# A change to a kernel

A Trainium2 kernel in raw Bass. Each change is traced through the code before it is run; then its result is given, and at the end why.

## The inputs

From the reference program:

~~~python
D_MODEL = 1024
BATCH = 1
SEQ = 512
DEPTH = 1
HEAD_DIM = 64
DIL_CONFIGS = ((128, 1), (512, 4), (2048, 16))
N_DIL_GROUPS = 3
DIL_HEADS = 4
DIL_WIDTH = DIL_HEADS * HEAD_DIM
MOBA_HEADS = 8
MOBA_WIDTH = MOBA_HEADS * HEAD_DIM
MOBA_BLOCK = 256
MOBA_TOPK = 3
MOBA_QCHUNK = 16
RMS_EPS = 1e-6
NEG_INF = -1e30
SPLIT_SIZES = (N_DIL_GROUPS * 3 * DIL_WIDTH, DIL_WIDTH, 3 * MOBA_WIDTH, MOBA_WIDTH, D_MODEL, D_MODEL)
IN_COLS = N_DIL_GROUPS * 3 * DIL_WIDTH + DIL_WIDTH + 4 * MOBA_WIDTH + 2 * D_MODEL
kernel_name = 'hybrid_dilated_moba_gated'
_drawn_inputs = setup_inputs
def setup_inputs(seed: int = 0) -> dict:
    key = jax.random.key(seed)
    ks = jax.random.split(key, 8)
    x = jax.random.normal(ks[0], (BATCH, SEQ, D_MODEL), jnp.float32)
    norm_g = 1.0 + 0.05 * jax.random.normal(ks[1], (DEPTH, D_MODEL), jnp.float32)
    w_in = jax.random.normal(ks[2], (DEPTH, D_MODEL, IN_COLS), jnp.float32) * D_MODEL ** -0.5
    b_merge = 0.1 * jax.random.normal(ks[3], (DEPTH, 2 * D_MODEL), jnp.float32)
    w_pa = jax.random.normal(ks[4], (DEPTH, DIL_WIDTH, D_MODEL), jnp.float32) * DIL_WIDTH ** -0.5
    w_pb = jax.random.normal(ks[5], (DEPTH, MOBA_WIDTH, D_MODEL), jnp.float32) * MOBA_WIDTH ** -0.5
    w_out = jax.random.normal(ks[6], (DEPTH, D_MODEL, D_MODEL), jnp.float32) * D_MODEL ** -0.5
    final_g = 1.0 + 0.05 * jax.random.normal(ks[7], (D_MODEL,), jnp.float32)
    return {'x': x, 'norm_g': norm_g, 'w_in': w_in, 'b_merge': b_merge,
            'w_pa': w_pa, 'w_pb': w_pb, 'w_out': w_out, 'final_g': final_g}
def setup_inputs(seed=0):
    import zlib
    import numpy as np
    out = dict(_drawn_inputs(seed))
    spreads = {}
    factors = {'norm_g': 3.942, 'b_merge': 8.0}
    for name, (base, spread) in spreads.items():
        noise = np.random.default_rng([zlib.crc32(name.encode()), seed]).standard_normal(out[name].shape)
        drawn = base * np.exp(spread * noise) if base else spread * noise
        out[name] = jnp.asarray(drawn.astype(out[name].dtype))
    for name, factor in factors.items():
        out[name] = (out[name] * factor).astype(out[name].dtype)
    return out
~~~

## The kernel

This version passes the check below. Parts that the changes do not touch are left out, as marked.

~~~python
from contextlib import ExitStack
import concourse.bass as bass
from concourse import mybir
import numpy as np
F32 = mybir.dt.float32
F32R = mybir.dt.float32r
I32 = mybir.dt.int32
ALU = mybir.AluOpType
ACT = mybir.ActivationFunctionType
AX = mybir.AxisListType
P = 128
SEQ = 512
D = 1024
TT = SEQ // P
KT_D = D // P
HD = 64
HU = 4
UW = HU * HD
EPS = 1e-6
BIG = 1e32
# ... lines 21 to 26 stand in the diff
DIL = [1, 4, 16]
C_A = NDIL * 3 * UW
# ... lines 29 to 37 left out
for u, kind in enumerate(UNITS):
# ... lines 39 to 50 left out
OPS = []
for kind, c in PARTS:
# ... lines 53 to 58 left out
for part in PARTS:
# ... lines 60 to 64 left out
for kind, c in LOADS[len(CHUNKS):]:
# ... lines 66 to 72 left out
for m in reversed(range(len(SPLITS))):
# ... lines 74 to 76 left out
    elif item[1] < 2:
# ... lines 78 to 80 left out
assert all(DUE[a] <= DUE[b] for a, b in zip(SPLITS, SPLITS[1:]))
def first_due(q):
# ... lines 83 to 89 stand in the diff
NWS = len(W_PLACES)
NWB = 5
# ... lines 92 to 94 left out
NRAW = 3
# ... lines 96 to 102 left out
LOAD_OF = {item: n for n, item in enumerate(LOADS)}
def step_kind(n):
    return CHUNKS[n // 2][0]
# ... lines 106 to 113 left out
def pbank(n):
    return n % 2
# ... lines 116 to 122 left out
    return sum(1 for m in range(n) if in_residues(m))
def taken_count(n):
    return sum(1 for m in range(n + 1)
               if m % 2 == n % 2 and not stacks(m) and not in_residues(m))
# ... lines 127 to 145 left out
    for i, (at, n) in enumerate(prow(kind)):
# ... lines 147 to 152 left out
    T_KEYS.append((sum(n for _, n in T_KEYS), max(SEQ - P * _kt, 256)))
# ... lines 154 to 169 left out
HEADS = []
# ... lines 171 to 173 left out
    x.n, x.unit, x.kind = h, h // HU, UNITS[h // HU]
    x.local, x.pair, x.part = h % HU, (h % HU) // 2, HD * (h % 2)
    x.fills, x.rows, x.blocks, x.minima = fills(x.kind), prow(x.kind), blocks(x.kind), minima(x.kind)
    x.s0, x.m0, x.t0 = _s, _m, _t
# ... lines 178 to 184 left out
assert TURN_BANK.index(2) % 2 == 0
# ... lines 186 to 188 left out
    return 6 * (h // HU + 1) + h % HU
# ... lines 190 to 201 stand in the diff
def gated_in(slot):
    return [n for n, g in enumerate(GATED) if g[0] == slot]
# ... lines 204 to 209 stand in the diff
        def sb(name, shape, dt, stack=top):
            return stack.enter_context(nc.sbuf_tensor(name, shape, dt))
        def sem(name):
            return top.enter_context(nc.semaphore(name))
        raw = sb("raw", [P, NRAW, KT_D * 256], F32)
        wstack = ExitStack()
# ... lines 216 to 224 left out
        o_dil = sb("o_dil", [P, NDIL, TT, UW], F32, ostack)
        with ExitStack() as stack:
            V_odd = sb("V_odd", [P, TT, UW], F32, stack)
# ... lines 228 to 240 left out
        ident = sb("ident", [P, P], F32)
# ... lines 242 to 265 left out
        astack = ExitStack()
# ... lines 267 to 269 left out
        with ExitStack() as stack:
            V_even = sb("V_even", [P, TT, UW], F32, stack)
            with ExitStack() as inner:
                fold_one = sb("fold_one", [P, 4, 256], F32, inner)
            ws_fifth = sb("ws_fifth", [P, 2, 512], F32R, stack)
        V_split_even = sb("V_split_even", [P, TT, HU, 2, HD], F32R, astack)
# ... lines 276 to 282 stand in the diff
            third_full = sb("third_full", [P, 512], F32, stack)
            third_parts = sb("third_parts", [P, 2, 512], F32R, stack)
        pT_hi = sb("pT_hi", [P, T_WIDE], F32R, astack)
        pT_lo = sb("pT_lo", [P, T_WIDE], F32R, astack)
        o_lows = sb("o_lows", [HD, SEQ], F32, astack)
        o_full = sb("o_full", [P, 4, SEQ], F32, astack)
        zf = sb("zf", [P, 6, SEQ], F32, astack)
        dil_T = sb("dil_T", [P, 2, SEQ], F32, astack)
# ... lines 291 to 293 left out
        gdif = sb("gdif", [P, NDIL * TT, NDIL, HU], F32, astack)
        gexp = sb("gexp", [P, NDIL * TT, NDIL, HU], F32, astack)
        gsum = sb("gsum", [P, NDIL * TT, NDIL, HU], F32, astack)
        gtot = sb("gtot", [P, NDIL * TT, HU], F32, astack)
        grec = sb("grec", [P, NDIL * TT, HU], F32, astack)
        coef = sb("coef", [P, NDIL * TT, HU], F32, astack)
        fmin = sb("fmin", [P, 2 * HU, TT], F32, astack)
        fsum = sb("fsum", [P, 2 * HU, TT], F32, astack)
# ... lines 302 to 308 stand in the diff
        t_two = sb("t_two", [P, 4, 2, 512], F32R)
        with ExitStack() as stack:
            gate_first = sb("gate_first", [P, 4, SEQ], F32, stack)
        merged_first = sb("merged_first", [P, 4, SEQ], F32R)
# ... lines 313 to 321 left out
        ps = top.enter_context(nc.psum_tensor("ps", [P, 8, 512], F32))
        def ybank(d):
            return TB if d == ND - 1 else SB
        SB, TB, PVB, MB = 2, 4, 6, 7
        TURN_BANKS = [TB, TB + 1, MB]
# ... lines 327 to 354 left out
        folds_out = [sem(f"folds_out{i}") for i in range(4)]
        wq_in = [sem(f"wq_in{i}") for i in range(2)]
        ws_ready = sem("ws_ready")
        ws_hi = sem("ws_hi")
# ... lines 359 to 364 stand in the diff
        third_out = [sem(f"third_out{i}") for i in range(2)]
# ... lines 366 to 391 left out
        folded_hi = sem("folded_hi")
        folded_lo = sem("folded_lo")
# ... lines 394 to 405 left out
        proj_taken = [sem(f"proj_taken{b}") for b in range(2)]
# ... lines 407 to 412 left out
        misc_taken = sem("misc_taken")
# ... lines 414 to 417 left out
        turned = sem("turned")
        turn_taken = [sem(f"turn_taken{b}") for b in range(3)]
        valued = sem("valued")
        v_split_hi = sem("v_split_hi")
        turned_hi = sem("turned_hi")
        frec_ready = sem("frec_ready")
        normed = sem("normed")
        o_lows_ready = sem("o_lows_ready")
        values_taken = sem("values_taken")
# ... lines 427 to 432 left out
        gexp_ready = sem("gexp_ready")
        coef_ready = sem("coef_ready")
        o_scaled = sem("o_scaled")
# ... lines 436 to 497 left out
        def fold_full(n):
            return fold_two[:, :, :] if n % 2 else fold_one[:, :, :]
# ... lines 500 to 551 left out
        def residue_order(kind, t):
            return t if kind in (BAND, FULL) else t.rearrange("p (i r) -> p r i", r=TT)
        def residue_major(kind, t):
            return t if kind in (BAND, FULL) else t.rearrange("p (r i) -> p r i", r=TT)
        def nmin(h, i, n=1):
            if h.unit < NDIL:
                return stats[:, i:i + n, 8 * h.unit + h.local]
            return fmin[:, h.n - NDIL * HU, i:i + n]
        def row_sum(h, i):
# ... lines 561 to 570 stand in the diff
        def halves(e):
            return slice(HD * e, HD * e + HD), slice(HD - HD * e, 2 * HD - HD * e)
        def before_in_place(n):
            last = HEADS[HU * (n // 6 - 1) + 2 * (n % 2) + 1]
            return last.s0 + len(last.fills)
        def turn_taken_wait(eng, fill):
            b = TURN_BANK[fill]
            eng.wait_ge(turn_taken[b], bank_turns(b, fill + 1))
# ... lines 579 to 589 left out
        def _(sp):
            for i in range(TT):
                sp.dma_start(xs[:, i, :], x_t[:, i, :]).then_inc(x_in[i], 16)
            def place_values(u):
                V = V_odd if u % 2 else V_even
# ... lines 595 to 604 left out
                    heads = KTs[:, 2 * j + e, :, :].bitcast(F32)
                    sp.dma_start(heads[other, :, :], heads[same, :, :]).then_inc(k_copied[j], 16)
# ... lines 607 to 613 stand in the diff
                    sp.wait_ge(folds_out[k], 16)
                else:
# ... lines 616 to 621 stand in the diff
            def load_fold(m):
                sp.dma_start(folded[:, m, :, :, :].rearrange("p e k c -> p (e k c)").bitcast(F32),
                             folds_dram[:, m, :]).then_inc(folds_in[m], 16)
            for n, (k, c) in enumerate(LOADS):
# ... lines 626 to 636 left out
                slot, s = raw[:, n % NRAW, :], raw_in[n % NRAW]
# ... lines 638 to 646 left out
                elif k == "y":
                    at = P * c
                    dst = slot[:, 0:6 * P].rearrange("p (k c) -> p k c", k=6)
                    sp.dma_start(dst[:, 0:2, :], w_pa_t[:, :, at:at + P]).then_inc(s, 16)
                    sp.dma_start(dst[:, 2:6, :], w_pb_t[:, :, at:at + P]).then_inc(s, 16)
                else:
                    dst = slot.rearrange("p (k c) -> p k c", k=KT_D)
                    if n == 0:
                        at = CHUNKS[c][1]
                        sp.dma_start(dst[:, :, 0:P], w_in_t[:, :, at:at + P]).then_inc(first_half_in[0], 16)
                        sp.dma_start(dst[:, :, P:256], w_in_t[:, :, at + P:at + 256]).then_inc(first_half_in[1], 16)
# ... lines 658 to 669 stand in the diff
                    sp.wait_ge(scored, _s)
                    for m in (1, 0, 2):
                        load_fold(m)
                if (k, c) == ("r", 0):
                    sp.wait_ge(valued, NH)
                    load_fold(3)
            sp.wait_ge(masked, _s)
            sp.dma_start(fg[:, :], final_g.partition_broadcast(P)).then_inc(fg_in, 16)
# ... lines 678 to 696 left out
        def _(pool):
# ... lines 698 to 728 left out
            link(nc.gpsimd.affine_select(out=d_quad[:], in_=d_quad[:], compare_op=ALU.is_ge, fill=BIG, base=0,
# ... lines 730 to 735 stand in the diff
            pool.wait_ge(first_half_in[0], 16)
            nc.gpsimd.tensor_copy(hi[:, low_k, :], src[:, low_k, :]).then_inc(first_hi, 1)
            pool.wait_ge(first_hi, 1)
            nc.gpsimd.tensor_tensor(lo[:, low_k, :], src[:, low_k, :], hi[:, low_k, :].bitcast(F32),
                                    ALU.subtract).then_inc(first_lo, 1)
            nc.gpsimd.tensor_copy(hi[:, high_k, :], src[:, high_k, :]).then_inc(hi_ready, 1)
            pool.wait_ge(hi_ready, 1)
            nc.gpsimd.tensor_tensor(lo[:, high_k, :], src[:, high_k, :], hi[:, high_k, :].bitcast(F32),
                                    ALU.subtract).then_inc(lo_ready, 1)
            pool.wait_ge(first_half_in[1], 16)
            src, kt = raw_half(1)
            nc.gpsimd.tensor_copy(ring(w_hi, 1, kt), src).then_inc(hi_ready, 1)
            def normalise(h):
                pool.wait_ge(frec_ready, h.n - NDIL * HU + 1)
                for i, (at, n) in enumerate(h.rows):
                    row = probs[:, h.n % 2, at:at + n]
                    nc.gpsimd.tensor_tensor(row, row, frec[:, h.n - NDIL * HU, i:i + 1].broadcast_to([P, n]),
# ... lines 753 to 758 stand in the diff
                nc.gpsimd.tensor_tensor(o, o, c.unsqueeze(2).broadcast_to([P, TT * HU, HD]),
# ... lines 760 to 766 stand in the diff
                if item[0] == "wo":
                    k = item[1]
                    nc.gpsimd.tensor_tensor(wo("lo", k), raw_out(k), wo("hi", k).bitcast(F32),
                                            ALU.subtract).then_inc(lo_ready, 1)
# ... lines 771 to 773 left out
                nc.gpsimd.tensor_tensor(slot_of(w_lo, o), op_source(item), slot_of(w_hi, o).bitcast(F32),
                                        ALU.subtract).then_inc(lo_ready, 1)
            def third_sum(k):
                pool.wait_ge(wq_in[k % 2], 16 * (k // 2 + 1))
# ... lines 778 to 784 stand in the diff
                pool.wait_ge(third_hi, k + 1)
                hi, lo = (third_place(k)[:, e, :] for e in range(2))
                nc.gpsimd.tensor_tensor(lo, third_full[:, :], hi.bitcast(F32), ALU.subtract).then_inc(third_lo, 1)
            def add_to(dst, src, done):
                nc.gpsimd.tensor_tensor(dst, dst, src, ALU.add).then_inc(done, 1)
            def weigh(i, e, done):
                cols = res(i)[:, 512 * e:512 * e + 512]
                nc.gpsimd.tensor_tensor(cols, cols, fg[:, 512 * e:512 * e + 512], ALU.mult).then_inc(done, 1)
# ... lines 793 to 836 left out
        def _(pe):
# ... lines 838 to 867 left out
            def step_pieces(n):
# ... lines 869 to 891 left out
                def value_rows(i, ks):
                    t = 2 * (n % 2) + i
                    for k in ks:
# ... lines 895 to 899 left out
                        last = pe.matmul(o, hh, wl, start=False, stop=(k == KT_D - 1))
                    if i == 1 and ks[-1] == KT_D - 1:
                        last.then_inc(projected, 1)
# ... lines 903 to 906 left out
                first = pieces[0]
# ... lines 908 to 922 stand in the diff
                if f == 0:
                    pe.wait_ge(k_copied[h.pair], 32 * (h.unit + 1))
                    pe.wait_ge(stacked, q_stacks_before(q_step) + h.local % 2 + 1)
# ... lines 926 to 928 left out
                for i, at, k0, nk in h.fills[f][2]:
                    rows = slice(P * i, P * i + P)
                    if h.kind in RESIDUE:
                        last = pe.matmul(bank[:, at:at + 2 * nk].rearrange("p (a c) -> p a c", a=2),
# ... lines 933 to 958 left out
            def values(h):
# ... lines 960 to 965 left out
                else:
                    for j in range(2):
                        proj_taken_wait(pe, unit_step(h.unit, "v", j))
                if h.kind == FULL:
                    if h.n == NDIL * HU:
                        pe.wait_ge(zeros_ready, 2)
                    for kt, (at, n) in enumerate(T_KEYS):
                        for t in (pT_hi, pT_lo):
                            last = pe.matmul(ps[:, PVB, SEQ - n:SEQ],
                                             split_values(h.unit)[:, kt, h.local, :, :].rearrange("p a c -> p (a c)"),
                                             t[:, at:at + n], start=(kt == 0 and t is pT_hi),
# ... lines 977 to 982 stand in the diff
                    for b, kt in mine:
                        last = pe.matmul(ps[:, PVB, HD * i:HD * i + HD], probsT[:, P * b:P * b + P],
                                         V[:, kt, HD * h.local:HD * h.local + HD],
                                         start=((b, kt) == mine[0]), stop=((b, kt) == mine[-1]))
                last.then_inc(valued, 1)
            for s in range(NS):
                score, turn = [], []
                if s in SCORES:
                    h = HEADS[SCORES[s]]
                    score = [lambda h=h, f=f: scores(h, f) for f in range(len(h.fills))]
                if s in TURNS:
# ... lines 994 to 1000 stand in the diff
                if score:
# ... lines 1002 to 1004 left out
                for i, piece in enumerate(pieces):
# ... lines 1006 to 1011 left out
            def product(o):
                _, q, p = OPS[o]
# ... lines 1014 to 1118 left out
        def _(act):
# ... lines 1120 to 1128 left out
            def split_high(item):
# ... lines 1130 to 1132 left out
                if item[0] == "wo":
# ... lines 1134 to 1141 left out
                    nc.scalar.copy(wo("hi", m), raw_out(m)).then_inc(hi_ready, 1)
# ... lines 1143 to 1145 left out
                o = OP_OF[item]
                slot_free_wait(act, o)
# ... lines 1148 to 1159 stand in the diff
                nc.scalar.copy(ws_place(j)[:, 0, :], ps[:, MB, :]).then_inc(ws_hi, 1)
            def ws_store(j):
                act.wait_ge(ws_lo, j + 1)
                act.dma_start(wsums_dram[:, W_KEPT[j % 3], j // 3, :, :].rearrange("p e c -> p (e c)"),
                              ws_place(j).rearrange("p e c -> p (e c)").bitcast(F32)
                              ).then_inc(ws_out[j % NWB], 16)
            def third_high(k):
                act.wait_ge(third_ready, k + 1)
                if k > 1:
# ... lines 1169 to 1174 stand in the diff
                act.dma_start(wsums_dram[:, 2, k, :, :].rearrange("p e c -> p (e c)"),
                              third_place(k).rearrange("p e c -> p (e c)").bitcast(F32)
                              ).then_inc(third_out[k % 2], 16)
# ... lines 1178 to 1219 left out
            def take_step(n):
# ... lines 1221 to 1223 left out
                if kind in ("k", "q", "v"):
# ... lines 1225 to 1227 left out
                    if kind in "kq":
                        for e in range(2):
                            same, _ = halves(e)
                            dst = KTs[same, 2 * j + e, 0, :] if kind == "k" else QTs[same, 2 * j + e, :]
                            nc.scalar.activation(residue_major(UNITS[u], dst), residue_order(UNITS[u], src[same, :]),
# ... lines 1233 to 1246 stand in the diff
                                           src).then_inc(v_rows_ready, 1)
                elif kind == "z":
                    act.wait_ge(projected, n + 1)
                    nc.scalar.activation(zf[:, n - NZ0, :], src, ACT.Tanh, scale=0.5).then_inc(z_tanh, 1)
                elif kind in ("ra", "rb"):
                    act.wait_ge(projected, n + 1)
                    b = kind == "rb"
                    act.wait_ge(turned, _t)
                    nc.scalar.activation(gate(b, 0, j), src, ACT.Tanh, scale=0.5,
                                         bias=hbias[:, 8 * b + j:8 * b + j + 1]).then_inc(proj_taken[pbank(n)], 1)
            def take_turns(h):
                for f in range(h.tfills):
                    if h.kind == FULL:
                        act.wait_ge(turned, h.t0 + f + 1)
                        act.wait_ge(valued, h.n)
# ... lines 1262 to 1264 left out
                        src, dst = ps[:, TURN_BANKS[f], 0:n], turned_columns(pT_hi, f)
# ... lines 1266 to 1271 stand in the diff
                            act.wait_ge(valued, h.n)
                        n = P * len(h.blocks[4 * f:4 * f + 4])
                        nc.scalar.copy(probsT[:, 512 * f:512 * f + n],
                                       ps[:, TB, 0:n]).then_inc(turn_taken[0], 1)
            def exps(h, between):
                for i, (at, n) in enumerate(h.rows):
# ... lines 1278 to 1282 left out
                    if i == 1:
# ... lines 1284 to 1292 stand in the diff
                act.wait_ge(exp_ready, TT * HU * (g + 1))
                cols = slice(8 * g, 8 * g + 8)
                act.dma_start(by_position(g)[:, :, cols], stats[:, :, cols]).then_inc(stats_out, 16)
            def load_stats():
                act.wait_ge(stats_out, 16 * NDIL)
                for g in range(NDIL):
                    dst = stats3[:, TT * g:TT * g + TT, :, :].rearrange("p n g c -> p n (g c)")
                    act.dma_start(dst, by_position(g)).then_inc(stats_in, 16)
# ... lines 1301 to 1315 left out
            for s in range(NS):
# ... lines 1317 to 1338 left out
                for n in gated_in(s - 2):
                    _, w, c = GATED[n]
                    if n == 0:
                        act.wait_ge(misc_ready, len(MISC))
                    if w == "a":
                        act.wait_ge(dil_gated, c + 1)
                    else:
# ... lines 1346 to 1352 stand in the diff
                    take_o_lows(HEADS[VALUES[s]])
                if s in TURNS:
                    take_turns(HEADS[TURNS[s]])
                if s == COEF - 1:
# ... lines 1357 to 1427 left out
        def _(dve):
# ... lines 1429 to 1470 left out
            def stack_parts(n):
                unit = UNITS[n // 6]
                for e in range(2):
# ... lines 1474 to 1476 left out
                    if step_kind(n) == "q":
                        hi, lo = (residue_major(unit, QTs[rows, 2 * (n % 2) + e, :]) for rows in (same, other))
                        nc.vector.scalar_tensor_tensor(out=lo, in0=src, scalar=HD ** -0.5,
                                                       in1=hi.bitcast(F32), op0=ALU.mult,
                                                       op1=ALU.subtract).then_inc(stacked, 1)
                    else:
                        hi, lo = (residue_major(unit, KTs[same, 2 * (n % 2) + e, part, :]) for part in range(2))
                        nc.vector.tensor_tensor(lo, src, hi.bitcast(F32), ALU.subtract).then_inc(k_low, 1)
            def take_step(n):
# ... lines 1486 to 1492 stand in the diff
                                            hi.bitcast(F32), ALU.subtract).then_inc(proj_taken[pbank(n)], 1)
                elif kind == "z":
                    z = zf[:, n - NZ0, :]
# ... lines 1496 to 1512 stand in the diff
            def gate_moba(c):
                dve.wait_ge(values_taken, NDIL * HU + 2 * c + 2)
                proj_taken_wait(dve, NZ0 + 2 + c)
                z = zf[:, 2 + c, :]
                nc.vector.tensor_tensor(z, o_full[:, c, :], z, ALU.mult).then_inc(moba_gated, 1)
# ... lines 1518 to 1521 left out
            def gated_lows(n):
                _, w, c = GATED[n]
                t = c if w == "a" else 2 + c
                dve.wait_ge(gated_hi, n + 1)
                nc.vector.tensor_tensor(gat_lo[:, t, :], zf[:, t, :], gat_hi[:, t, :].bitcast(F32),
                                        ALU.subtract).then_inc(gated_lo, 1)
# ... lines 1528 to 1534 stand in the diff
                            src = src.rearrange("p (a c) -> p a c", a=2)
# ... lines 1536 to 1541 stand in the diff
                            dve.wait_ge(valued, h.n)
                        n = P * len(h.blocks[4 * f:4 * f + 4])
                        nc.vector.tensor_copy(probsT[:, 512 * f:512 * f + n],
                                              ps[:, TB + 1, 0:n]).then_inc(turn_taken[1], 1)
            def mask_fill(h, f):
                lo, hi, _ = h.fills[f]
                dve.wait_ge(scored, h.s0 + f + 1)
                if h.n >= 2 and f == 0:
                    last = HEADS[h.n - 2]
                    dve.wait_ge(turned, last.t0 + last.tfills)
                at = pfill(h.kind, f)
                dst = probs[:, h.n % 2, at + lo:at + hi]
                if h.kind in RESIDUE:
                    dist = (d_quad if h.kind == QUAD else d_hex)[:, :].unsqueeze(1).broadcast_to([P, 2, P])
                    dst = dst.rearrange("p (i c) -> p i c", i=2)
# ... lines 1557 to 1574 left out
            def softmax_in(h, between):
                k = 0
                for f in range(len(h.fills)):
                    mask_fill(h, f)
                    if f == min(1, len(h.fills) - 1):
                        between()
                    while k < len(h.minima) and h.minima[k][2] < f:
                        min_rows(h, k)
                        k += 1
                while k < len(h.minima):
# ... lines 1585 to 1597 stand in the diff
                dve.wait_ge(stats_in, 16 * NDIL)
                m = [stats3[:, :, g, 0:HU] for g in range(NDIL)]
                link(nc.vector.tensor_tensor(gmin[:], m[0], m[1], ALU.min))
                link(nc.vector.tensor_tensor(gmin[:], gmin[:], m[2], ALU.min))
                nc.vector.tensor_tensor(gdif[:], gmin[:].unsqueeze(2).broadcast_to([P, NDIL * TT, NDIL, HU]),
                                        stats3[:, :, :, 0:HU], ALU.subtract).then_inc(gdif_ready, 1)
            def coef_end():
                dve.wait_ge(gexp_ready, 1)
                link(nc.vector.tensor_tensor(gsum[:], gexp[:], stats3[:, :, :, HU:2 * HU], ALU.mult))
                link(nc.vector.tensor_tensor(gtot[:], gsum[:, :, 0, :], gsum[:, :, 1, :], ALU.add))
                link(nc.vector.tensor_tensor(gtot[:], gtot[:], gsum[:, :, 2, :], ALU.add))
# ... lines 1609 to 1616 stand in the diff
                dve.wait_ge(consumed, OP_OF[("y", d, 1)] + 1)
                if c == 0:
# ... lines 1619 to 1629 left out
                nc.vector.tensor_tensor(merged_part("lo", d), ps[:, ybank(d), :], merged_part("hi", d).bitcast(F32),
                                        ALU.subtract).then_inc(mrg_lo_ready, 1)
# ... lines 1632 to 1677 left out
            def fold(n):
# ... lines 1679 to 1693 left out
                elif n == 2:
                    dve.wait_ge(folded_lo, 1)
                    add(hi[0], hi[2], ALU.subtract, 1)
                    add(out, lo[0], ALU.add, 2)
                    add(out, lo[2], ALU.subtract, 3)
                else:
                    dve.wait_ge(folded_lo, 2)
# ... lines 1701 to 1707 stand in the diff
                _, q, p = OPS[o]
# ... lines 1709 to 1788 left out
                nc.vector.tensor_tensor(ms_part(n, "lo", c), ms_bank(n, c), ms_part(n, "hi", c).bitcast(F32),
                                        ALU.subtract).then_inc(ms_lo, 1)
# ... lines 1791 to 1795 left out
            for s in range(NS):
# ... lines 1797 to 1800 left out
                for n in gated_in(s - 1):
                    _, w, c = GATED[n]
                    (gate_dilated if w == "a" else gate_moba)(c)
# ... lines 1804 to 1813 stand in the diff
                    coef_end()
                if s in VALUES:
                    take_values(HEADS[VALUES[s]])
                if s in SCORES and HEADS[SCORES[s]].kind == FULL:
                    recips(HEADS[SCORES[s]])
# ... lines 1819 to 1947 left out
~~~

## The check

Each version is built for the chip and then run in the instruction-level simulator with its race detector on. The run must end, and the outputs must be finite and agree with the reference within bounds. A version can fail by a data race, a semaphore race, a deadlock, NaN or inf, wrong values, a read of memory that it has not written, or a refusal by the build. The simulator fills memory that was never written with NaN and refuses most reads of bytes that still belong to an earlier tile.

## Change 1, to the kernel above

~~~diff
--- before.py
+++ after.py
@@ -21,6 +21,7 @@
 BAND, QUAD, HEX, FULL = range(4)
 UNITS = [BAND, QUAD, HEX, FULL, FULL]
 RESIDUE = (QUAD, HEX)
+SPLIT = (BAND, FULL)
 NU = len(UNITS)
 NH = NU * HU
 NDIL = 3
@@ -83,7 +84,9 @@
     return OP_OF[("r", q, 0)] - AHEAD
 FOLD_SLOTS = [2, 3, 4, 10]
 FOLD_COUNT = [0, 3, 5, 8, 10]
-FOLD_STORES = [7, 8, 9, 9]
+FOLD_STORES = [6, 7, 8, 9]
+EARLY_AT = [0, 1, 2, 2]
+COEF_LOAD = 18
 W_PLACES = [(12, 1), (13, 1), (14, 1), (15, 1), (16, 0), (16, 1), (17, 1), (18, 1), (19, 1), (20, 1), (21, 1), (22, 0)]
 W_END = (22, 1)
 W_KEPT = [0, 1, 3]
@@ -190,12 +193,10 @@
 SCORES = {scores_slot(h): h for h in range(NH)}
 TURNS = {scores_slot(h) + 1: h for h in range(NH)}
 VALUES = {scores_slot(h) + 2: h for h in range(NH)}
-MISC = []
 COEF = scores_slot(NDIL * HU - 1) + 2
 COEF_END = COEF + 5
-SCALED = [COEF + 6, COEF + 6, COEF + 7]
-NTURN = 2
-MISC += [(COEF + 7 + 2 * g + c, (c, g)) for g in range(NTURN) for c in range(2)]
+SCALED = [COEF + 8, COEF + 6, COEF + 7]
+MISC = [(COEF_END + 1, "coef")] + [(COEF + 9 + c, c) for c in range(2)]
 LAST_MISC = scores_slot(NH - 1) + 2
 GATED = [(LAST_MISC, "a", 0), (LAST_MISC, "b", 0), (LAST_MISC, "b", 1),
          (LAST_MISC + 1, "a", 1), (LAST_MISC + 1, "b", 2), (LAST_MISC + 1, "b", 3)]
@@ -204,6 +205,7 @@
 def hybrid_layer_program(nc, x, norm_g, w_in, b_merge, w_pa, w_pb, w_out, final_g, out):
     stats_dram = nc.dram_tensor("stats_by_position", (SEQ, NDIL * 8), F32, kind="Internal").ap()
     folds_dram = nc.dram_tensor("folds", (P, 4, 2048), F32, kind="Internal").ap()
+    coef_dram = nc.dram_tensor("coef_by_head", (2, 2, SEQ), F32, kind="Internal").ap()
     wsums_dram = nc.dram_tensor("output_weight_sums", (P, 4, 4, 2, 512), F32, kind="Internal").ap()
     top = ExitStack()
     with top:
@@ -276,7 +278,10 @@
         with ExitStack() as stack:
             probsT = sb("probsT", [P, 7 * P], F32, stack)
             early = ExitStack()
-            folded_early = sb("folded_early", [P, 4, 2, 4, 256], F32R, early)
+            folded_early = sb("folded_early", [P, 3, 2, 4, 256], F32R, early)
+            band_hi = sb("band_hi", [P, 8 * P], F32R, early)
+            band_lo = sb("band_lo", [P, 8 * P], F32R, early)
+            band_lows = sb("band_lows", [HD, SEQ], F32, early)
             early.close()
             wq_raw = sb("wq_raw", [P, 2, 2, D], F32, stack)
             ws_parts = sb("ws_parts", [P, 3, 2, 512], F32R, stack)
@@ -302,7 +307,9 @@
         frec = sb("frec", [P, 2 * HU, TT], F32, astack)
         with ExitStack() as stack:
             V_rows = sb("V_rows", [P, TT, UW], F32, stack)
-        third_again = sb("third_again", [P, 2, 512], F32R, astack)
+        with ExitStack() as stack:
+            third_again = sb("third_again", [P, 2, 512], F32R, stack)
+        coef_rows = sb("coef_rows", [P, 2, SEQ], F32, astack)
         astack.close()
         hstack.close()
         t_three = sb("t_three", [P, 4, 2, 512], F32R)
@@ -359,6 +366,9 @@
         ws_lo = sem("ws_lo")
         ws_out = [sem(f"ws_out{i}") for i in range(NWB)]
         zeros_ready = sem("zeros_ready")
+        band_zeros = sem("band_zeros")
+        coef_out = sem("coef_out")
+        coef_in = sem("coef_in")
         third_ready = sem("third_ready")
         third_hi = sem("third_hi")
         third_lo = sem("third_lo")
@@ -561,10 +571,18 @@
             if h.unit < NDIL:
                 return stats[:, i, 8 * h.unit + HU + h.local:8 * h.unit + HU + h.local + 1]
             return fsum[:, h.n - NDIL * HU, i:i + 1]
+        BAND_PIECES = [[(0, 512, 0)], [(0, 256, 512), (256, P, 896)]]
+        BAND_HIGHS = 3 * HU
+        def band_out(c):
+            return o_dil[:, BAND, :, :].rearrange("p t c -> p (t c)")[:, SEQ * c:SEQ * c + SEQ]
+        def coef_turned():
+            return gdif[0:TT * HU, :, :, :].rearrange("p n g h -> p (n g h)")[:, 0:P]
+        def lows_count(h):
+            return h.n + 1 if h.kind == BAND else h.n - NDIL * HU + HU + 1
         def split_values(u):
             return V_split_odd if u % 2 else V_split_even
         def v_steps_before(n):
-            return sum(1 for m in range(n) if step_kind(m) == "v" and UNITS[m // 6] == FULL)
+            return sum(1 for m in range(n) if step_kind(m) == "v" and UNITS[m // 6] in SPLIT)
         def turned_columns(t, f):
             t = t[:, T_FILL * f:T_FILL * f + T_FILL]
             return t if f < 2 else t.rearrange("p (a b c) -> p a b c", a=2, b=2)[:, :, 0, :]
@@ -607,7 +625,7 @@
             def store_fold(m):
                 sp.wait_ge(folded_lo, m + 1)
                 sp.dma_start(folds_dram[:, m, :],
-                             folded_early[:, m, :, :, :].rearrange("p e k c -> p (e k c)").bitcast(F32)
+                             folded_early[:, EARLY_AT[m], :, :, :].rearrange("p e k c -> p (e k c)").bitcast(F32)
                              ).then_inc(folds_out[m], 16)
             def load_output_weights(k):
                 if k < 2:
@@ -616,6 +634,16 @@
                     sp.wait_ge(ws_ready, 3 * (k - 1))
                     sp.wait_ge(third_ready, k - 1)
                 sp.dma_start(wq_raw[:, k % 2, :, :], w_out_t[:, :, k, :]).then_inc(wq_in[k % 2], 16)
+            def place_coef():
+                sp.wait_ge(misc_taken, 1)
+                rows = coef_dram.rearrange("c e (t s) -> (c e t) s", t=TT)
+                sp.dma_start(rows, coef_turned()).then_inc(coef_out, 16)
+                sp.wait_ge(coef_out, 16)
+                sp.wait_ge(third_out[1], 32)
+                for c in range(2):
+                    for e in range(2):
+                        sp.dma_start(coef_rows[HD * e:HD * e + HD, c, :],
+                                     coef_dram[c, e, :].partition_broadcast(HD)).then_inc(coef_in, 16)
             def load_sum(n, t):
                 sp.dma_start(t[:, :, :, :].rearrange("p k e c -> p (k e c)").bitcast(F32),
                              wsums_dram[:, n, :, :, :].rearrange("p k e c -> p (k e c)")).then_inc(t_in[n], 16)
@@ -658,12 +686,14 @@
                     else:
                         at = CHUNKS[c][1] if k == "w" else (C_RA, C_RB)[SEVEN[c][0]] + 256 * SEVEN[c][1]
                         sp.dma_start(dst, w_in_t[:, :, at:at + 256]).then_inc(s, 16)
-                if n in FOLD_STORES:
+                if n in FOLD_STORES[:3]:
                     store_fold(FOLD_STORES.index(n))
                 if n in W_LOADS:
                     load_output_weights(W_LOADS.index(n))
                 if n == FOLD_STORES[3]:
                     store_fold(3)
+                if n == COEF_LOAD:
+                    place_coef()
                 if n == len(CHUNKS) - 1:
                     for m in range(4):
                         sp.wait_ge(folds_out[m], 16)
@@ -730,6 +760,8 @@
                                          pattern=[[-1, P]], channel_multiplier=1))
             nc.gpsimd.iota(d_hex[:].bitcast(I32), [[-1, P]], base=0, channel_multiplier=1).then_inc(consts_ready, 1)
             pool.wait_ge(consts_ready, 2)
+            for t in (band_hi, band_lo):
+                nc.gpsimd.tensor_scalar(t[:, 6 * P:7 * P], ident[:], 0.0, None, ALU.mult).then_inc(band_zeros, 1)
             src, kt = raw_half(0)
             hi, lo = ring(w_hi, 0, kt), ring(w_lo, 0, kt)
             low_k, high_k = slice(0, FIRST_K), slice(FIRST_K, KT_D)
@@ -753,6 +785,13 @@
                                             ALU.mult).then_inc(normed, 1)
             def scale_group(g):
                 pool.wait_ge(values_taken, HU * (g + 1))
+                if g == BAND:
+                    pool.wait_ge(coef_in, 64)
+                    out_rows = o_dil[:, BAND, :, :].rearrange("p t c -> p (t c)")
+                    nc.gpsimd.tensor_tensor(dil_T[:, :, :].rearrange("p c s -> p (c s)"), out_rows,
+                                            coef_rows[:, :, :].rearrange("p c s -> p (c s)"),
+                                            ALU.mult).then_inc(o_scaled, 1)
+                    return
                 pool.wait_ge(coef_ready, NDIL)
                 o = o_dil[:, g, :, :].rearrange("p t (h c) -> p (t h) c", c=HD)
                 c = coef[:, TT * g:TT * g + TT, :].rearrange("p t h -> p (t h)")
@@ -760,7 +799,7 @@
                                         ALU.mult).then_inc(o_scaled, 1)
             def add_residue_groups():
                 quad, hexa = (o_dil[:, g, :, :].rearrange("p t c -> p (t c)") for g in (QUAD, HEX))
-                pool.wait_ge(o_scaled, NDIL)
+                pool.wait_ge(o_scaled, NDIL - 1)
                 nc.gpsimd.tensor_tensor(quad, quad, hexa, ALU.add).then_inc(o_scaled, 1)
             def split_low(item):
                 pool.wait_ge(hi_ready, split_count(item))
@@ -778,7 +817,7 @@
                 if k:
                     pool.wait_ge(third_lo, k)
                 else:
-                    pool.wait_ge(folds_out[3], 16)
+                    pool.wait_ge(valued, HU)
                 nc.gpsimd.tensor_tensor(third_full[:, :], wq(k, 1, 1), wq(k, 0, 1),
                                         ALU.subtract).then_inc(third_ready, 1)
             def third_low(k):
@@ -908,15 +947,21 @@
                 pieces[0] = lambda: (start(), first())
                 return pieces
             misc_begun, third_begun = [0], [0]
-            def turn_misc(m, c, g):
+            def turn_misc(m, at):
                 if m:
                     pe.wait_ge(misc_taken, m)
                 if third_begun[0]:
                     pe.wait_ge(turn_taken[2], third_begun[0])
                 misc_begun[0] += 1
-                pe.wait_ge(o_scaled, 1 if g == BAND else NDIL + 1)
-                for t in range(TT):
-                    last = pe.transpose(ps[:, MB, P * t:P * t + P], o_dil[:, g, t, P * c:P * c + P], ident[:, :])
+                if at == "coef":
+                    pe.wait_ge(coef_ready, 1)
+                    last = pe.transpose(ps[0:TT * HU, MB, 0:P], coef[:, 0:TT, :].rearrange("p a b -> p (a b)"),
+                                        ident[:, :])
+                else:
+                    pe.wait_ge(o_scaled, NDIL)
+                    for t in range(TT):
+                        last = pe.transpose(ps[:, MB, P * t:P * t + P], o_dil[:, QUAD, t, P * at:P * at + P],
+                                            ident[:, :])
                 last.then_inc(misc_ready, 1)
             def scores(h, f):
                 q_step = unit_step(h.unit, "q", h.pair)
@@ -977,6 +1022,18 @@
                                              stop=(kt == TT - 1 and t is pT_lo))
                     last.then_inc(valued, 1)
                     return
+                if h.kind == BAND:
+                    if h.n == 0:
+                        pe.wait_ge(band_zeros, 2)
+                    for kt in (0, 2, 1, 3):
+                        at = P * min(kt, TT - 2)
+                        for t in (band_hi, band_lo):
+                            last = pe.matmul(ps[:, PVB, at:at + 2 * P],
+                                             split_values(h.unit)[:, kt, h.local, :, :].rearrange("p a c -> p (a c)"),
+                                             t[:, 2 * P * kt:2 * P * kt + 2 * P], start=(kt == 0 and t is band_hi),
+                                             stop=(kt == TT - 1 and t is band_lo))
+                    last.then_inc(valued, 1)
+                    return
                 V = V_odd if h.unit % 2 else V_even
                 for i in range(TT):
                     mine = [(b, kt) for b, (q, kt, _) in enumerate(h.blocks) if q == i]
@@ -994,7 +1051,7 @@
                     h = HEADS[TURNS[s]]
                     turn = [lambda h=h, f=f: turns(h, f) for f in range(h.tfills)]
                 between = score[:2]
-                misc = [lambda m=m, at=at: turn_misc(m, *at) for m, (slot, at) in enumerate(MISC) if slot == s]
+                misc = [lambda m=m, at=at: turn_misc(m, at) for m, (slot, at) in enumerate(MISC) if slot == s]
                 value = [lambda: values(HEADS[VALUES[s]])] if s in VALUES else []
                 between += misc + value if score else [lambda: None] * 3 * len(value) + value + misc
                 between += score[2:] + turn
@@ -1148,12 +1205,15 @@
                 nc.scalar.copy(slot_of(w_hi, o), op_source(item)).then_inc(hi_ready, 1)
             def fold_high(n):
                 act.wait_ge(folded_full, FOLD_COUNT[n + 1])
-                nc.scalar.copy(folded_early[:, n, 0, :, :], fold_full(n)).then_inc(folded_hi, 1)
+                if n == 3:
+                    act.wait_ge(folds_out[2], 16)
+                nc.scalar.copy(folded_early[:, EARLY_AT[n], 0, :, :], fold_full(n)).then_inc(folded_hi, 1)
             def ws_high(j):
                 if j == 0:
                     act.wait_ge(folded_lo, 4)
-                elif 2 <= j < NWB:
-                    act.wait_ge(folds_out[2 + (j == 4)], 16)
+                    act.wait_ge(valued, HU)
+                elif j == 2:
+                    act.wait_ge(folds_out[3], 16)
                 elif j >= NWB:
                     act.wait_ge(ws_out[j % NWB], 16 * (j // NWB))
                 act.wait_ge(ws_ready, j + 1)
@@ -1169,6 +1229,8 @@
                     act.wait_ge(third_out[k % 2], 16 * (k // 2))
                 elif k:
                     act.wait_ge(v_placed, 16 * TT * 2)
+                else:
+                    act.wait_ge(values_taken, HU)
                 nc.scalar.copy(third_place(k)[:, 0, :], third_full[:, :]).then_inc(third_hi, 1)
             def third_store(k):
                 act.wait_ge(third_lo, k + 1)
@@ -1233,14 +1295,13 @@
                                                  ACT.Copy,
                                                  scale=HD ** -0.5 if kind == "q" else 1.0).then_inc(split_hi, 1)
                     else:
-                        if UNITS[u] == FULL:
-                            act.wait_ge(valued, HU * (u - 1))
+                        if UNITS[u] in SPLIT:
+                            if u:
+                                act.wait_ge(valued, HU * (u - 1))
+                            elif j:
+                                act.wait_ge(folded_lo, 3)
                             nc.scalar.copy(split_values(u)[:, 2 * j:2 * j + 2, :, 0, :],
                                            src.rearrange("p (t h c) -> p t h c", t=2, h=HU)).then_inc(v_split_hi, 1)
-                        elif UNITS[u] == BAND:
-                            V = V_odd if u % 2 else V_even
-                            nc.scalar.copy(V[:, 2 * j:2 * j + 2, :].rearrange("p t c -> p (t c)"),
-                                           src).then_inc(proj_taken[pbank(n)], 1)
                         else:
                             act.wait_ge(v_placed, 16 * TT * (u - 1))
                             nc.scalar.copy(V_rows[:, 2 * j:2 * j + 2, :].rearrange("p t c -> p (t c)"),
@@ -1266,6 +1327,13 @@
                         if f == 2:
                             src = src.rearrange("p (a c) -> p a c", a=2)
                         nc.scalar.copy(dst, src).then_inc(turned_hi, 1)
+                    elif h.kind == BAND:
+                        act.wait_ge(turned, h.t0 + f + 1)
+                        if h.n:
+                            act.wait_ge(valued, h.n)
+                        for at, n, to in BAND_PIECES[f]:
+                            nc.scalar.copy(band_hi[:, to:to + n],
+                                           ps[:, TURN_BANKS[f], at:at + n]).then_inc(turned_hi, 1)
                     elif (h.t0 + f) % 2 == 0:
                         act.wait_ge(turned, h.t0 + f + 1)
                         if h.n:
@@ -1284,9 +1352,9 @@
                         between()
             def take_o_lows(h):
                 act.wait_ge(valued, h.n + 1)
-                if h.n > NDIL * HU:
+                if h.n:
                     act.wait_ge(values_taken, h.n)
-                nc.scalar.copy(o_lows[:, :], ps[HD:2 * HD, PVB, :]).then_inc(o_lows_ready, 1)
+                nc.scalar.copy(band_lows[:, :] if h.kind == BAND else o_lows[:, :], ps[HD:2 * HD, PVB, :]).then_inc(o_lows_ready, 1)
             def by_position(g):
                 return stats_dram.rearrange("(n p) c -> p n c" if DIL[g] == 1 else "(p n) c -> p n c", p=P)
             def store_stats(g):
@@ -1346,7 +1414,7 @@
                         act.wait_ge(moba_gated, c + 1)
                     t = c if w == "a" else 2 + c
                     nc.scalar.copy(gat_hi[:, t, :], zf[:, t, :]).then_inc(gated_hi, 1)
-                lows_due = s in VALUES and HEADS[VALUES[s]].kind == FULL
+                lows_due = s in VALUES and HEADS[VALUES[s]].kind in SPLIT
                 if s in SCORES:
                     exps(HEADS[SCORES[s]], lambda: lows_due and take_o_lows(HEADS[VALUES[s]]))
                 elif lows_due:
@@ -1486,7 +1554,7 @@
                 kind, u, j = step_kind(n), n // 6, n % 2
                 if kind in "kq":
                     stack_parts(n)
-                elif kind == "v" and UNITS[u] == FULL:
+                elif kind == "v" and UNITS[u] in SPLIT:
                     dve.wait_ge(v_split_hi, v_steps_before(n) + 1)
                     hi, lo = (split_values(u)[:, 2 * j:2 * j + 2, :, part, :] for part in range(2))
                     nc.vector.tensor_tensor(lo, ps[:, pbank(n), :].rearrange("p (t h c) -> p t h c", t=2, h=HU),
@@ -1496,17 +1564,18 @@
                     dve.wait_ge(z_tanh, n - NZ0 + 1)
                     nc.vector.scalar_tensor_tensor(out=z, in0=z, scalar=1.0, in1=ps[:, pbank(n), :],
                                                    op0=ALU.add, op1=ALU.mult).then_inc(proj_taken[pbank(n)], 1)
-            def take_misc(m, c, g):
+            def take_misc(m, at):
                 dve.wait_ge(misc_ready, m + 1)
-                src, acc = ps[:, MB, :], dil_T[:, c, :]
-                if g == 0:
-                    nc.vector.tensor_copy(acc, src).then_inc(misc_taken, 1)
+                if at == "coef":
+                    dve.wait_ge(gexp_ready, 1)
+                    nc.vector.tensor_copy(coef_turned(), ps[0:TT * HU, MB, 0:P]).then_inc(misc_taken, 1)
                 else:
-                    dve.wait_ge(misc_taken, m)
-                    acc = residue_order(g, acc)
-                    nc.vector.tensor_tensor(acc, residue_major(g, src), acc, ALU.add).then_inc(misc_taken, 1)
+                    dve.wait_ge(o_scaled, NDIL + 1)
+                    acc = residue_order(QUAD, dil_T[:, at, :])
+                    nc.vector.tensor_tensor(acc, residue_major(QUAD, ps[:, MB, :]), acc,
+                                            ALU.add).then_inc(misc_taken, 1)
             def gate_dilated(c):
-                m = [at for _, at in MISC].index((c, NTURN - 1))
+                m = [at for _, at in MISC].index(c)
                 dve.wait_ge(misc_taken, m + 1)
                 proj_taken_wait(dve, NZ0 + c)
                 nc.vector.tensor_tensor(zf[:, c, :], dil_T[:, c, :], zf[:, c, :], ALU.mult).then_inc(dil_gated, 1)
@@ -1528,7 +1597,7 @@
             def take_turns(h):
                 for f in range(h.tfills):
                     if h.kind == FULL:
-                        dve.wait_ge(turned_hi, 3 * (h.n - NDIL * HU) + f + 1)
+                        dve.wait_ge(turned_hi, BAND_HIGHS + 3 * (h.n - NDIL * HU) + f + 1)
                         n = P * len(h.blocks[4 * f:4 * f + 4])
                         src = ps[:, TURN_BANKS[f], 0:n]
                         if f == 2:
@@ -1536,6 +1605,12 @@
                         nc.vector.tensor_tensor(turned_columns(pT_lo, f), src,
                                                 turned_columns(pT_hi, f).bitcast(F32),
                                                 ALU.subtract).then_inc(turn_taken[f], 1)
+                    elif h.kind == BAND:
+                        dve.wait_ge(turned_hi, 3 * h.n + 2 * f + 1)
+                        for at, n, to in BAND_PIECES[f]:
+                            low = nc.vector.tensor_tensor(band_lo[:, to:to + n], ps[:, TURN_BANKS[f], at:at + n],
+                                                          band_hi[:, to:to + n].bitcast(F32), ALU.subtract)
+                        low.then_inc(turn_taken[f], 1)
                     elif (h.t0 + f) % 2 == 1:
                         dve.wait_ge(turned, h.t0 + f + 1)
                         if h.n:
@@ -1585,13 +1660,17 @@
                     min_rows(h, k)
                     k += 1
             def take_values(h):
-                if h.unit < NDIL:
+                if h.kind == BAND:
+                    dve.wait_ge(o_lows_ready, lows_count(h))
+                    nc.vector.tensor_tensor(band_out(h.pair)[h.part:h.part + HD, :], ps[0:HD, PVB, :],
+                                            band_lows[:, :], ALU.add).then_inc(values_taken, 1)
+                elif h.unit < NDIL:
                     dve.wait_ge(valued, h.n + 1)
                     nc.vector.tensor_copy(o_dil[:, h.unit, :, HD * h.local:HD * h.local + HD],
                                           ps[:, PVB, 0:UW].rearrange("p (t c) -> p t c", t=TT)
                                           ).then_inc(values_taken, 1)
                 else:
-                    dve.wait_ge(o_lows_ready, h.n - NDIL * HU + 1)
+                    dve.wait_ge(o_lows_ready, lows_count(h))
                     dst = o_full[h.part:h.part + HD, (h.n - NDIL * HU) // 2, :]
                     nc.vector.tensor_tensor(dst, ps[0:HD, PVB, :], o_lows[:, :], ALU.add).then_inc(values_taken, 1)
             def coef_begin():
@@ -1609,8 +1688,10 @@
                 link(nc.vector.reciprocal(grec[:], gtot[:]))
                 for g in range(NDIL):
                     r = slice(TT * g, TT * g + TT)
-                    nc.vector.tensor_tensor(coef[:, r, :], gexp[:, r, g, :], grec[:, r, :],
-                                            ALU.mult).then_inc(coef_ready, 1)
+                    dst = coef[:, r, :]
+                    if g == BAND:
+                        dst = dst.rearrange("p a b -> p (a b)").rearrange("p (h t) -> p t h", h=HU)
+                    nc.vector.tensor_tensor(dst, gexp[:, r, g, :], grec[:, r, :], ALU.mult).then_inc(coef_ready, 1)
             def merge(d):
                 c, j = d // 2, d % 2
                 ga, gb_ = (gate(b, c, j) for b in range(2))
@@ -1701,7 +1782,7 @@
                     add(hi[1], out, ALU.subtract, 1)
                     add(out, lo[1], ALU.add, 2)
             def fold_low(n):
-                hi, lo = (folded_early[:, n, e, :, :] for e in range(2))
+                hi, lo = (folded_early[:, EARLY_AT[n], e, :, :] for e in range(2))
                 dve.wait_ge(folded_hi, n + 1)
                 nc.vector.tensor_tensor(lo, fold_full(n), hi.bitcast(F32), ALU.subtract).then_inc(folded_lo, 1)
             def combine(o):
@@ -1804,10 +1885,10 @@
                 misc = [(m, at) for m, (slot, at) in enumerate(MISC) if slot == s]
                 weight_sums((s, 0))
                 if s in SCORES:
-                    softmax_in(HEADS[SCORES[s]], lambda: [take_misc(m, *at) for m, at in misc])
+                    softmax_in(HEADS[SCORES[s]], lambda: [take_misc(m, at) for m, at in misc])
                 else:
                     for m, at in misc:
-                        take_misc(m, *at)
+                        take_misc(m, at)
                 if s == COEF:
                     coef_begin()
                 if s == COEF_END:
~~~

### Trace

**1. Hunks, in order.**
- Constants: `SPLIT`, `FOLD_STORES` [6,7,8,9], `EARLY_AT`, `COEF_LOAD` 18.
- Slots: `SCALED` and `MISC` are renumbered.
- Memory: `coef_dram` is new. `folded_early` drops to 3 slots, and `band_hi`, `band_lo`, `band_lows` join it. `third_again` is now scoped, and `coef_rows` goes over it.
- Semaphores `band_zeros`, `coef_out`, `coef_in`, then helper functions.
- SP: fold stores move earlier; `place_coef`.
- Pool: zeros, BAND scaling, two altered waits.
- PE: coefficient transpose, BAND values matmuls.
- ACT: fold, ws, third, V split, turns, lows.
- DVE: V lows, misc, turns, values, coefficient layout, fold lows.

**2. Space.** After `probsT`, early holds 24 + 4 + 4 + 2 = 34 KiB per partition. The other occupant is `wq_raw` 16 + `ws_parts` 12 + `third_full` 2 + `third_parts` 4 = 34 KiB. They are equal, so nothing grows there. `coef_rows` is 2·512·4 = 4 KiB, the size of `V_rows` and `third_again`.

**3. Who shares bytes with the band tiles?** Relative to early: fold slots at 0, 8, 16 KiB; `band_hi` 24–28, `band_lo` 28–32, `band_lows` 32–34. `ws_parts[2]` is 24–28, `third_full` 28–30, `third_parts` 30–34.
- `third_full` is first written after `pool.wait_ge(valued, HU)`, when the last BAND matmul has read `band_lo`.
- `third_parts` also covers `band_lows`; `third_high(0)` has `act.wait_ge(values_taken, HU)`, after DVE's last read of it.
- ACT's `ws_high(0)` waits `valued, HU`, and later ws copies follow it in ACT's queue.

**4. Fold slot 2, used twice.** `fold_high(3)` overwrites fold 2's bytes after `folds_out[2]` reaches 16, and DVE's low follows `folded_hi`. `ws_parts[0]` and `[1]` occupy 16–24, now holding fold 3. Could j=0 or 1 land there? `ws_place` is left out, but the old waits gave j=2 and 3 the fold 2 condition and j=4 the fold 3 condition, which matches `ws_parts` 0, 1, 2 for j=2, 3, 4. The new `elif j == 2` waits `folds_out[3]` and covers these.

**5. V split for unit 0.** `V_split_even` is 8 KiB: t=0,1 lie on `V_even`, t=2,3 on `fold_one` and `ws_fifth`. The j=1 copy waits `folded_lo, 3`; folds 0 and 2 use `fold_one`, fold 3 uses `fold_two`. Thus the last use of `fold_one` is over. Could this block? Fold 2 belongs to slot 4 and v step 5 comes after it; the call sites are left out, so their placing within ACT and DVE cannot be confirmed. `v_split_hi` counts: step 4 wants 1, step 5 wants 2, step 18 wants 3, matching ACT's increments.

**6. BAND turns.** Each head has seven blocks. Taking (query, key) in order gives (0,0),(1,0),(1,1),(2,1),(2,2),(3,2),(3,3), whether ordered by query or by key. Fill 0 goes to columns 0–511, fill 1 to 512–767 and 896–1023. Columns 768–895 are the zeros Pool writes, and no piece overwrites them.

ACT increments `turned_hi` three times per head: head 0 f=0 wants 1, f=1 wants 3; head 3 wants 10 and 12. FULL then starts at `BAND_HIGHS` = 12, so its first wait is 13. DVE's f=1 has two subtractions and increments on the second only. The Trainium skill's ScalarE/VectorE queues are strict FIFO, with the next operation held until the pipe empties, so the last increment covers both.

ACT and DVE never read one turn bank together: DVE waits for ACT's count on that fill.

**7. BAND values.** Order kt 0, 2, 1, 3; outputs 0–255, 256–511, 128–383, 256–511. Only the first matmul has `start`. The Trainium skill's page on PSUM says that clears bits for the whole bank, and a matmul without it overwrites where bits are clear and adds where set. So kt=2 overwrites clear columns, and kt=1 and kt=3 add. For kt=3 the moving columns are 768–1023: zeros for query tile 2, real data for tile 3. Correct sums result, with V high parts in partitions 0–63 and low parts in 64–127.

`band_zeros, 2` guards the first read of the zeros. Rewriting `band_hi` waits `valued, h.n`; `band_lo` follows through `turned_hi`.

**8. Lows and results.** `take_o_lows` waits `values_taken, h.n`, so the previous head's lows were consumed. `lows_count` is 1..4 for BAND and 5 for head 12, in ACT's order. Head 3 writes `band_out(1)` on partitions 64–127, giving channel 128·c + 64·e + d by position: the layout `dil_T` needs. The operands are one PSUM and one SBUF tensor, legal for VectorE.

**9. Coefficient path.** COEF = 21+2 = 23, `COEF_END` = 28, so the coefficient transpose is at 29, QUAD and HEX scaling at 29 and 30, BAND at 31, misc 0 and 1 at 32 and 33. For BAND, `coef` is stored as h·4 + t, so the transpose gives 16 rows of 128, which `"(c e t) s"` reads as head 2c+e. `gdif` holds 144 elements per partition, enough for 128; DVE waits `gexp_ready`, so ACT has finished reading it.

`coef_out` 16 orders the DRAM write before the broadcasts; four loads give 64, exactly the Pool wait.

**10. Can SP block for ever?** `place_coef` needs `misc_taken` 1 (slot 29). If the later block with `sp.wait_ge(scored, _s)` preceded it, slot 33's scores would be needed before slot 31's scaling: DVE's misc at 32 waits `o_scaled` 4, and a cycle would close. That block is at `len(CHUNKS) - 1`. Projection steps include 15 q/k/v chunks, 3 z chunks, and the `ra` and `rb` chunks, 20 in all, so it is load 19. Load 18 comes first, and the cycle is absent.

**11. o_scaled.** QUAD and HEX make 2, the sum 3, BAND 4. PE waits 3 and DVE waits 4. This requires the sum to be issued before BAND; the call of `add_residue_groups` is left out, though its reduced wait fits slot 30.

**12. dil_T.** It overlaps `third_parts`, whose last store raises `third_out[0]`. Pool is behind `coef_in`, SP, and DVE's slot 29. The former DVE write was printed without a store wait, so any such wait lies in unseen lines. The added `third_out[1]` 32 covers `third_again` under `coef_rows`; `V_rows` was closed by `v_placed` at `third_high(1)`.

**13. Weighing.** No printed line shows a fault. Remaining risk is in unseen call order: fold 2 against v step 5, the residue sum, and the `dil_T` overlay. The riskiest new access is the broadcast into `coef_rows`, closed by `sp.wait_ge(third_out[1], 32)`. The forecast is a pass.

Verdict before the run: it passes the check (chance of passing: 74 in 100).

### Result

The version passed the check. It also gave the right result on a Trainium2 chip.

## Why change 1 passed

A near version failed with a data race:

~~~text
PsumBankConflict: PSUM bank conflict (core 0): DVE READ(ps) and the earlier Activation READ(ps) both use PSUM bank 5, partitions 0-31, and nothing orders them: the earlier instruction is Activation instruction #54 and engine DVE is only synchronized with Activation instructions through #53.
Prior Instruction I-4110 : ACT TensorCopy out=[dt.float32r@band_hi_set+896:[[1024, 128], [1, 128]]] in=[dt.float32@ps_set+2816:[[4096, 128], [1, 128]]]  update:S[turned_hi]++1
[cut]
~~~

From that version to this one:

~~~diff
--- before.py
+++ after.py
@@ -1031,5 +1031,5 @@
                             last = pe.matmul(ps[:, PVB, at:at + 2 * P],
                                              split_values(h.unit)[:, kt, h.local, :, :].rearrange("p a c -> p (a c)"),
-                                             t[:, 2 * P * kt:2 * P * kt + 2 * P], start=(kt in (0, 2) and t is band_hi),
+                                             t[:, 2 * P * kt:2 * P * kt + 2 * P], start=(kt == 0 and t is band_hi),
                                              stop=(kt == TT - 1 and t is band_lo))
                     last.then_inc(valued, 1)
@@ -1607,6 +1607,6 @@
                                                 ALU.subtract).then_inc(turn_taken[f], 1)
                     elif h.kind == BAND:
-                        for g, (at, n, to) in enumerate(BAND_PIECES[f]):
-                            dve.wait_ge(turned_hi, 3 * h.n + f + g + 1)
+                        dve.wait_ge(turned_hi, 3 * h.n + 2 * f + 1)
+                        for at, n, to in BAND_PIECES[f]:
                             low = nc.vector.tensor_tensor(band_lo[:, to:to + n], ps[:, TURN_BANKS[f], at:at + n],
                                                           band_hi[:, to:to + n].bitcast(F32), ALU.subtract)
~~~

The place most easily broken is the second fill of a BAND turn. `BAND_PIECES[1]` has two pieces, both read from `TURN_BANKS[1]`, which is bank 5. ScalarE makes two copies there and increments `turned_hi` after each. The line that keeps VectorE out is `dve.wait_ge(turned_hi, 3 * h.n + 2 * f + 1)`: for head 0 it waits for 1 on fill 0 and 3 on fill 1, so both copies have finished before VectorE reads the bank.

The near version waited `3 * h.n + f + g + 1`, which gives 2 and then 3 on fill 1. At 2 the first piece is ready, but ScalarE may still be copying the second. The message shows this: the ScalarE copy into `band_hi_set+896` reads `ps_set+2816`, and 5·512 + 256 = 2816. VectorE was synchronized only through #53, the copy was #54.

The near version's other difference, `start=(kt in (0, 2) and t is band_hi)`, has no part in this message. It is a second fault: by the PSUM page the start at kt=2 clears the bits of the whole bank, so kt=1 would overwrite columns 128–255 and lose what kt=0 put there.

The rule comes from the message and the PSUM skill page: two engines may not access one bank and quadrant together, reads and disjoint columns included. By that page the near version could also raise a collision on a chip, if the two reads met in time; not run.

The trace in hindsight. The forecast was right. Step 6 decided it: "DVE waits for ACT's count on that fill", recounted as 1 and 3 for head 0, 10 and 12 for head 3. Step 7's "Only the first matmul has `start`" covers the near version's other line.

False in step 6: "the next operation held until the pipe empties". The VectorE page says an operation that is not held starts earlier, and that the drain is no data-visibility fence.

Step 4's `ws_place`, step 5's call order, step 10's 20 chunks, step 11's sum call and step 12's store rest on left-out lines. If `CHUNKS` held 19, `place_coef` would still precede the `len(CHUNKS) - 1` block, by the printed order. The pass settles these doubts for the simulator, and the right result on the chip covers that run.

To carry over. When two engines read one PSUM bank and quadrant in several pieces, check that the second engine waits for the first engine's last piece in that bank and quadrant, since a per-piece count orders the data but leaves the bank and quadrant shared.
